# A change to a kernel

A Trainium2 kernel in Tile. Each change is traced through the code before it is run; then its result is given, and at the end why.

## The inputs

From the reference program:

~~~python
D_MODEL = 1024
BATCH = 1
SEQ = 1024
DEPTH = 1
D_MIX = D_MODEL
ATTN_HEADS = 4
QK_NOPE_DIM = 128
QK_ROPE_DIM = 64
QK_HEAD_DIM = QK_NOPE_DIM + QK_ROPE_DIM
V_HEAD_DIM = 128
ATTN_WIDTH = ATTN_HEADS * V_HEAD_DIM
Q_LORA_RANK = 256
KV_LORA_RANK = 128
ROPE_THETA = 10000.0
Q_BLOCK = 128
LRU_WIDTH = D_MIX - ATTN_WIDTH
LRU_HEADS = 4
LRU_BLOCK = LRU_WIDTH // LRU_HEADS
CONV_WIDTH = 4
LRU_C = 8.0
IN_SPLITS = [Q_LORA_RANK,
             Q_LORA_RANK + KV_LORA_RANK,
             Q_LORA_RANK + KV_LORA_RANK + QK_ROPE_DIM,
             Q_LORA_RANK + KV_LORA_RANK + QK_ROPE_DIM + LRU_WIDTH]
IN_PROJ_WIDTH = Q_LORA_RANK + KV_LORA_RANK + QK_ROPE_DIM + 2 * LRU_WIDTH
N_GROUPS = 4
EXPERTS_PER_GROUP = 8
N_EXPERTS = N_GROUPS * EXPERTS_PER_GROUP
TOP_K = 2
D_FF_EXPERT = 256
MOE_BLOCK = 128
EPS = 1e-6
kernel_name = 'hymba_mla_rglru_hmoe_adaln_layer'
~~~

The reference program's inputs, by name, type and shape:

~~~text
x: float32 [1, 1024, 1024]
c: float32 [1, 1024]
positions: int32 [1, 1024]
w_ada: float32 [1, 1024, 6144]
b_ada: float32 [1, 6144]
norm1_g: float32 [1, 1024]
w_in: float32 [1, 1024, 1472]
q_a_norm: float32 [1, 256]
w_q_b: float32 [1, 256, 768]
kv_a_norm: float32 [1, 128]
w_kv_b: float32 [1, 128, 1024]
q_norm: float32 [1, 192]
k_norm: float32 [1, 192]
conv_w: float32 [1, 4, 512]
conv_b: float32 [1, 512]
lru_wa: float32 [1, 4, 128, 128]
lru_ba: float32 [1, 512]
lru_wx: float32 [1, 4, 128, 128]
lru_bx: float32 [1, 512]
lru_lambda: float32 [1, 512]
attn_out_norm: float32 [1, 512]
lru_out_norm: float32 [1, 512]
w_out: float32 [1, 1024, 1024]
norm2_g: float32 [1, 1024]
w_router_group: float32 [1, 1024, 4]
b_router_group: float32 [1, 4]
w_router_expert: float32 [1, 1024, 32]
b_router_expert: float32 [1, 32]
w_gate: float32 [1, 32, 1024, 256]
w_up: float32 [1, 32, 1024, 256]
w_down: float32 [1, 32, 256, 1024]
~~~

## The kernel

This version passes the check below. Parts that the changes do not touch are left out, as marked.

~~~python
import numpy as np
from contextlib import ExitStack
import concourse.bass as bass
import concourse.tile as tile
from concourse import mybir
from concourse._compat import with_exitstack
from concourse.masks import make_identity
F32 = mybir.dt.float32
F32R = mybir.dt.float32r
BF = mybir.dt.bfloat16
I32 = mybir.dt.int32
U32 = mybir.dt.uint32
AF = mybir.ActivationFunctionType
OP = mybir.AluOpType
AX = mybir.AxisListType
PSUM = bass.MemoryType.PSUM
DRAM = bass.MemoryType.DRAM
D = 1024
S = 1024
NT = 8
# ... lines 21 to 27 stand in the diff
TWO_PI = 6.283185307179586
COLS = [("c", 8), ("n1g", 8), ("qa", 2), ("kva", 1), ("cw", 16), ("cb", 4), ("ba", 4), ("bx", 4),
        ("lam", 4), ("gq", 1), ("gk", 1), ("ao", 4), ("lo", 4), ("bada", 16), ("n2g", 8)]
COFF = {}
_o = 0
for _n, _w in COLS:
    COFF[_n] = (_o, _w)
    _o += _w
# ... lines 36 to 50 left out
GRP = [list(range(16 + 4 * g, 20 + 4 * g)) for g in range(4)]
UNITS = [(0, 0), (1, 0), (2, 0), (2, 1), (2, 2), GRP[0], (3, 0), (3, 1), (3, 2), GRP[1], (4, 0), (4, 1), (5, 0), (6, 0),
# ... lines 53 to 56 left out
def drain(g):
    for _ in g:
        pass
def merge(*gs):
    live = [[iter(g), n, 0] for g, n in gs]
    while live:
        m = min(live, key=lambda r: (r[2] + 1) / r[1])
        try:
            next(m[0])
            m[2] += 1
        except StopIteration:
            live.remove(m)
@with_exitstack
def layer(ctx, tc, A, out, dbg=None, stop=None):
    nc = tc.nc
# ... lines 72 to 77 stand in the diff
    ps = ctx.enter_context(tc.tile_pool(name="ps", bufs=1, space=PSUM))
    dram = ctx.enter_context(tc.tile_pool(name="dram", bufs=1, space=DRAM))
    def blk(name, dt=F32):
# ... lines 81 to 88 stand in the diff
    def dump(name, ap):
        if dbg is not None and name in dbg:
            SY.dma_start(dbg[name], ap)
    def rsq(o, ss, mul, eps, shape):
        x = smc.tile(shape, F32, name="rs_x")
        V.tensor_scalar(x, ss, mul, eps, op0=OP.mult, op1=OP.add)
        yield
        i = smc.tile(shape, I32, name="rs_i")
        V.tensor_scalar(i, x.bitcast(I32), 1, None, op0=OP.logical_shift_right)
        yield
        y = smc.tile(shape, F32, name="rs_y")
        V.tensor_scalar(y.bitcast(I32), i, -1, 0x5F3759DF, op0=OP.mult, op1=OP.add)
        yield
        t = smc.tile(shape, F32, name="rs_t")
        for it in range(3):
            V.tensor_mul(t, y, y)
            yield
            V.scalar_tensor_tensor(t, t, -0.5, x, op0=OP.mult, op1=OP.mult)
            yield
            V.scalar_tensor_tensor(o if it == 2 else y, t, 1.5, y, op0=OP.add, op1=OP.mult)
            yield
    def split(src, hi, lo, scale=None):
        if scale is None:
            SC.activation(hi, src, AF.Copy)
            V.tensor_sub(lo, src, hi)
        else:
            SC.activation(hi, src, AF.Copy, scale=scale)
            V.scalar_tensor_tensor(lo, src, scale, hi, op0=OP.mult, op1=OP.subtract)
    def mm3(o, lhi, llo, rhi, rlo, first, last):
        T.matmul(o, lhi, rhi, start=first, stop=False)
        T.matmul(o, lhi, rlo, start=False, stop=False)
        T.matmul(o, llo, rhi, start=False, stop=last)
    def t3(ap, t):
        return ap.rearrange("p (t f) -> p t f", t=t)
    col = const.tile([128, NCOL], F32, name="col")
    SY.dma_start(col, A["cols"])
    xs = []
    for t in range(NT):
        xt = blk("xt")
        SY.dma_start(xt, A["x"][t * 128:(t + 1) * 128, :])
        xs.append(xt)
    wada = []
    for k in range(8):
        for j in range(2):
            w = blk("wada")
            SY.dma_start(w, A["w_ada"][k * 128:(k + 1) * 128, j * 1024:(j + 1) * 1024])
            wada.append(w)
    row = const.tile([128, NROW], F32, name="row")
    SC.dma_start(row, bass.AP(tensor=A["rows"].tensor, offset=A["rows"].offset, ap=[[0, 128], [1, NROW]]))
    pos_i = const.tile([128, NT], I32, name="pos_i")
    SC.dma_start(pos_i, A["pos_c"])
# ... lines 140 to 154 left out
    V.tensor_scalar(tokm, tokc[:, :NT], -float(S), None, op0=OP.add)
# ... lines 156 to 159 left out
    ones_c = ones_f[:, 0:1]
# ... lines 161 to 163 left out
    V.tensor_scalar(mask, dif, 0.0, NEG, op0=OP.is_gt, op1=OP.mult)
# ... lines 165 to 177 left out
    sq = blk("sq")
    for hf in range(2):
        for j in range(4):
            SC.activation(sq, xs[hf * 4 + j], AF.Square, accum_out=ss8[:, hf * 4 + j:hf * 4 + j + 1])
        hs = slice(hf * 4, hf * 4 + 4)
        drain(rsq(iv8[:, hs], ss8[:, hs], 1.0 / D, EPS, [128, 4]))
# ... lines 184 to 186 left out
        for k in range(8):
            pt = bank("pt")
            for j in range(4):
                T.transpose(pt[:, j * 128:(j + 1) * 128], xs[hf * 4 + j][:, k * 128:(k + 1) * 128], ident)
            SC.activation(xT[k][:, hf * 512:hf * 512 + 512], pt, AF.Copy)
# ... lines 192 to 196 left out
    V.tensor_tensor(ang, posf[:, :, None].to_broadcast([128, NT, 32]),
                    RW("freq")[:, None, :].to_broadcast([128, NT, 32]), op=OP.mult)
    MAG = 12582912.0
    V.tensor_scalar(kk, ang, 1.0 / TWO_PI, MAG, op0=OP.mult, op1=OP.add)
    V.tensor_scalar(kk, kk, -MAG, None, op0=OP.add)
    V.tensor_scalar(kh, kk, MAG * 4096.0, None, op0=OP.add)
    V.tensor_scalar(kh, kh, -MAG * 4096.0, None, op0=OP.add)
    V.tensor_sub(kk, kk, kh)
# ... lines 205 to 214 stand in the diff
    V.tensor_scalar(ang, ang, PI, -PI, op0=OP.min, op1=OP.max)
    SC.activation(sin, ang, AF.Sin)
    V.scalar_tensor_tensor(ang, ang, -1.0, ang, op0=OP.mult, op1=OP.max)
    V.tensor_scalar(ang, ang, -1.0, TWO_PI / 4, op0=OP.mult, op1=OP.add)
# ... lines 219 to 225 stand in the diff
            g1 = RW(gn)[:, hf * 32:hf * 32 + 32][:, None, :].to_broadcast([128, NT, 32])
            V.tensor_mul(a[:, :, hf * 32:hf * 32 + 32], cos, g1)
            g2 = RW(gn)[:, 32 - hf * 32:64 - hf * 32][:, None, :].to_broadcast([128, NT, 32])
            V.scalar_tensor_tensor(b[:, :, hf * 32:hf * 32 + 32], sin, 1.0 if hf else -1.0, g2,
                                   op0=OP.mult, op1=OP.mult)
        tabs[nm] = (a, b)
    sp4 = const.tile([128, 4], F32, name="sp4")
    lx, le, ld, l2, lp = (const.tile([128, 4], F32, name=n) for n in ("lx", "le", "ld", "l2", "lp"))
    V.scalar_tensor_tensor(lx, C("lam"), -1.0, C("lam"), op0=OP.mult, op1=OP.max)
    SC.activation(le, lx, AF.Exp, scale=-1.0)
    V.tensor_scalar(ld, le, 2.0, None, op0=OP.add)
# ... lines 237 to 245 left out
    V.scalar_tensor_tensor(lp, lp, 2.0, lx, op0=OP.mult, op1=OP.add)
    V.tensor_scalar(sp4, lp, 4.0, None, op0=OP.mult)
    wraw, wsp, gws = {}, {}, {}
    def load_in(i):
        if i >= len(FT):
            return
        kind, j = FT[i]
        M = 64 if kind == "kr" else 128
        f0 = FCOL[kind] + j * 128
        w = blk("win")
        v = t3(w, 8)[:, :, :M]
# ... lines 257 to 269 stand in the diff
        M = 64 if FT[i][0] == "kr" else 128
        wh, wl = (t3(blk(n, F32R), 8)[:, :, :M] for n in ("winh", "winl"))
        split(wraw[i], wh, wl)
        wsp[i] = (wh, wl)
    load_in(0)
    load_in(1)
    rst = blk("rst")
    rsti = rb[0].bitcast(I32)
    SY.dma_start(rsti, bass.AP(tensor=A["pos_r"].tensor, offset=A["pos_r"].offset, ap=[[0, 128], [1, S]]))
    V.tensor_scalar(rst, rsti, 0, None, op0=OP.is_equal)
    split_in(0)
    pm = bank("pm")
    for k in range(8):
        for i in range(4):
            T.matmul(pm[32 * i:32 * i + 32, :], cs32[:, k, :], wada[2 * k + i // 2][:, (i % 2) * 512:(i % 2) * 512 + 512],
                     start=(k == 0), stop=(k == 7), skip_group_check=True)
    mrow0 = half("mrow0")
    SC.activation(mrow0, pm, AF.Copy)
    pm2 = bank("pm2")
    for c in range(4):
        T.matmul(pm2[:, c:16:4], mrow0[:, c * 128:(c + 1) * 128], ident[:, 0:128:32], start=True, stop=True)
    modc = const.tile([128, 16], F32, name="modc")
    V.tensor_add(modc, pm2[:, :16], C("bada"))
# ... lines 293 to 296 left out
    for k in range(8):
        SC.activation(xT[k], xT[k], AF.Identity, scale=sc1[:, k:k + 1], bias=sh1[:, k:k + 1])
        hi, lo = blk("hTh", F32R), blk("hTl", F32R)
        (V if k % 2 == 0 else G).tensor_copy(hi, xT[k])
        V.tensor_sub(lo, xT[k], hi)
        hTh.append(hi)
        hTl.append(lo)
# ... lines 304 to 309 left out
    def ada():
        for g in (1, 2):
            pm = bank("pm")
            for k in range(8):
                ws = []
                for i in range(4):
                    w = half("wad")
                    SY.dma_start(w, A["w_ada"][k * 128:(k + 1) * 128, g * 2048 + i * 512:g * 2048 + (i + 1) * 512])
                    ws.append(w)
                for i in range(4):
                    T.matmul(pm[32 * i:32 * i + 32, :], cs32[:, k, :], ws[i], start=(k == 0), stop=(k == 7),
                             skip_group_check=True)
                yield
            bt = half("adab")
            for i in range(4):
                b = A["b_ada"]
                SY.dma_start(bt[32 * i:32 * i + 32, :],
                             bass.AP(tensor=b.tensor, offset=b.offset + g * 2048 + i * 512, ap=[[0, 32], [1, 512]]))
            V.tensor_add(bt, bt, pm)
            pmc = bank("pmc")
            for c in range(4):
                T.matmul(pmc[:, c:16:4], bt[:, c * 128:(c + 1) * 128], ident[:, 0:128:32], start=True, stop=True)
            V.tensor_copy(mc[g], pmc[:, :16])
            for i in range(4):
                G.dma_start(mod_d[g * 2048 + i * 512:g * 2048 + (i + 1) * 512], bt[32 * i:32 * i + 1, :])
    lru = [None] * 4
    sqL = blk("sqL")
    latq, sqq = [], []
# ... lines 338 to 344 stand in the diff
        V.tensor_mul(dst, src, a[:, t0:t0 + n])
        V.tensor_mul(tmp[:, :, 0:32], src[:, :, 32:64], b[:, t0:t0 + n, 0:32])
        V.tensor_mul(tmp[:, :, 32:64], src[:, :, 0:32], b[:, t0:t0 + n, 32:64])
        V.tensor_add(dst, dst, tmp)
    def project(i):
        M = 64 if FT[i][0] == "kr" else 128
        wh, wl = wsp.pop(i)
        pp = [bank("pp"), bank("pp1")]
        for k in range(8):
            for n in range(2):
                nsl = slice(n * 512, n * 512 + 512)
                mm3(pp[n][:M], wh[:, k], wl[:, k], hTh[k][:, nsl], hTl[k][:, nsl], k == 0, k == 7)
            if k % 2:
                yield
        hold[i] = pp
    NS = [slice(0, 512), slice(512, 1024)]
    def conv(i):
        j = FT[i][1]
        pp = hold.pop(i)
        xr, xc = blk("xr"), blk("xc")
        for n in range(2):
            SC.activation(xr[:, NS[n]], pp[n], AF.Copy)
        for n in range(2):
            SC.activation(xc[:, NS[n]], pp[n], AF.Identity, scale=C("cw", j * 4 + 3), bias=C("cb", j))
# ... lines 369 to 371 left out
        hi, lo = blk("xch", F32R), blk("xcl", F32R)
        split(xc, hi, lo)
        xcs.append(xc)
        xch.append(hi)
        xcl.append(lo)
    def gate(j):
        gs = {}
        for nm in ("wa", "wx"):
            hi, lo = gws.pop((j, nm))
            gt = blk("gt_" + nm)
            for n in range(2):
                pg = bank("pg")
                mm3(pg, hi, lo, xch[j][:, NS[n]], xcl[j][:, NS[n]], True, True)
                SC.activation(gt[:, NS[n]], pg, AF.Sigmoid, bias=C("ba" if nm == "wa" else "bx", j))
            gs[nm] = gt
        tau, ii = gs["wa"], gs["wx"]
        SC.activation(tau, tau, AF.Tanh, scale=sp4[:, j:j + 1])
        V.tensor_max(tau, tau, rst)
        q = blk("lq")
        V.tensor_scalar(q, tau, 1.0, None, op0=OP.add)
# ... lines 392 to 394 left out
        V.scalar_tensor_tensor(tau, tau, 2.0, q, op0=OP.mult, op1=OP.mult)
# ... lines 396 to 399 left out
    def lat_q(i):
        j = FT[i][1]
        pp = hold.pop(i)
        lt, sq = blk("latq"), blk("sqq")
        for n in range(2):
            SC.activation(lt[:, NS[n]], pp[n], AF.Copy, scale=C("qa", j))
            SC.activation(sq[:, NS[n]], pp[n], AF.Square)
        latq.append(lt)
        sqq.append(sq)
    def lat_q_norm():
        pc = bank("pc")
        for t in range(NT):
            for a in range(2):
                T.matmul(pc[:, t:t + 1], sqq[a][:, t * 128:(t + 1) * 128], ones_c, start=(a == 0), stop=(a == 1))
        drain(rsq(r_q, pc[:, :NT], 1.0 / 256, EPS, [128, NT]))
    latk = []
    def lat_k(i):
        pp = hold[i]
        sq = blk("sqk")
        for n in range(2):
            SC.activation(sq[:, NS[n]], pp[n], AF.Square)
        hold["sqk"] = sq
    def lat_k_norm(i):
        pp = hold.pop(i)
        sq = hold.pop("sqk")
        iv = blk("ivk")
        lkh, lkl = blk("latkh", F32R), blk("latkl", F32R)
        for n in range(2):
            pb = bank("pb")
            T.matmul(pb, ones_f, sq[:, NS[n]], start=True, stop=True)
            V.tensor_scalar(iv[:, NS[n]], pb, 1.0 / 128, EPS, op0=OP.mult, op1=OP.add)
        SC.activation(iv, iv, AF.Sqrt)
        V.reciprocal(iv, iv)
        for n in range(2):
            V.scalar_tensor_tensor(sq[:, NS[n]], pp[n], C("kva", 0), iv[:, NS[n]], op0=OP.mult, op1=OP.mult)
        split(sq, lkh, lkl)
        latk.extend([lkh, lkl])
    def k_rope(i):
        pp = hold.pop(i)
        kr = blk("krT")
        for n in range(2):
            SC.activation(kr[:64, NS[n]], pp[n][:64], AF.Copy)
        hold["kr"] = kr
    def k_rope_post():
        kr = hold.pop("kr")
        pk = bank("pk")
        for t in range(NT):
            T.transpose(pk[:, t * 64:(t + 1) * 64], kr[:64, t * 128:(t + 1) * 128], ident[:64, :64])
        kb = blk("kb")
        sqr, tmp = t3(kb[:, :512], NT), t3(kb[:, 512:], NT)
        SC.activation(sqr, t3(pk, NT), AF.Square)
        V.tensor_reduce(ssr, sqr, op=OP.add, axis=AX.X)
        rope(krr, t3(pk, NT), NT, "k", 0, tmp)
    def gelu(i):
        j = FT[i][1]
        pp = hold.pop(i)
        ge = blk("gelu")
        for n in range(2):
            SC.activation(ge[:, NS[n]], pp[n], AF.Gelu_apprx_tanh)
        V.tensor_mul(lru[j], lru[j], ge)
        if j == 0:
            SC.activation(sqL, lru[j], AF.Square)
        else:
            SC.activation(ge, lru[j], AF.Square)
            G.tensor_add(sqL, sqL, ge)
# ... lines 465 to 469 left out
    for i in range(8):
# ... lines 471 to 474 left out
        for s, _ in enumerate(project(i)):
# ... lines 476 to 494 left out
        if i == 3:
            wk = blk("wk")
            SY.dma_start(wk, A["w_kv_b"])
            SY.dma_start(wq, A["w_q_b"].rearrange("(k p) f -> p k f", p=128))
        if i == 5:
            wkh, wkl = blk("wkh", F32R), blk("wkl", F32R)
            split(wk, wkh, wkl)
    drain(ag)
    SCALE = 192.0 ** -0.5
    attn = [None] * 4
    sqA = None
    def prep(h, P):
# ... lines 507 to 509 left out
        P.update(kTh=kTh, kTl=kTl, ks=ks, vh=vh, vl=vl)
        lkh, lkl = latk
        for t0 in range(0, NT, 2):
            pkk = t3(bank("pkv"), 2)
# ... lines 514 to 518 left out
            SC.activation(t3(kraw[:, tv], 2), pkk[:, :, :128], AF.Copy)
            split(pkk[:, :, 128:], t3(vh[:, tv], 2), t3(vl[:, tv], 2))
            yield
        sq = blk("sqh")
        SC.activation(sq, kraw, AF.Square)
        ssk = sm.tile([128, NT], F32, name="ssk")
        V.tensor_reduce(ssk, t3(sq, NT), op=OP.add, axis=AX.X)
# ... lines 526 to 529 left out
        yield from rsq(ik, ssk, 1.0 / 192, EPS, [128, NT])
        k3 = t3(kraw, NT)
        G.tensor_mul(k3, k3, ik[:, :, None].to_broadcast([128, NT, 128]))
        kp3 = t3(sq, NT)
        for r in range(2):
            G.tensor_mul(kp3[:, :, r * 64:r * 64 + 64], krr, ik[:, :, None].to_broadcast([128, NT, 64]))
# ... lines 536 to 539 left out
        def q_mm(t0):
            pq = t3(bank("pq"), 2)[:, :, :192]
            for a in range(2):
                for k in range(2):
                    T.matmul(pq[:, a], latq[k][:, (t0 + a) * 128:(t0 + a) * 128 + 128], wq[:, k, h * 192:(h + 1) * 192],
                             start=(k == 0), stop=(k == 1))
            qn = sm.tile([128, 2, 128], F32, name="qn", bufs=2)
            SC.activation(qn, pq[:, :, :128], AF.Copy)
            sqh = sm.tile([128, 2, 192], F32, name="sqh2", bufs=1)
            SC.activation(sqh, pq, AF.Square)
            qp = sm.tile([128, 2, 128], F32, name="qp", bufs=2)
            tm = sm.tile([128, 2, 64], F32, name="qtmp", bufs=1)
            rope(qp[:, :, :64], pq[:, :, 128:], 2, "q", t0, tm)
# ... lines 553 to 555 left out
        def q_t(t0):
            qn, qp = qst.pop(t0)
            if t0 % 4 == 0:
                Q.update({n: half(n, F32R) for n in ("qTh", "qTl", "qs", "ql")})
                for n in Q:
                    P[n, t0 // 4] = Q[n]
            pt = bank("ptq")
            for a in range(2):
                T.transpose(pt[:, a * 128:(a + 1) * 128], qn[:, a], ident)
            for a in range(2):
                T.transpose(pt[:, 256 + a * 128:256 + (a + 1) * 128], qp[:, a], ident)
            tv = slice((t0 % 4) * 128, (t0 % 4) * 128 + 256)
            split(pt[:, :256], Q["qTh"][:, tv], Q["qTl"][:, tv])
            SC.activation(Q["qs"][:, tv], pt[:, 256:], AF.Copy)
            V.tensor_sub(Q["ql"][:64, tv], pt[:64, 256:], Q["qs"][:64, tv])
        def k_t(c0):
            tv = slice(c0 * 128, c0 * 128 + 512)
            pt = bank("ptk")
            for a in range(4):
                T.transpose(pt[:, a * 128:(a + 1) * 128], k3[:, c0 + a], ident)
            split(pt, kTh[:, tv], kTl[:, tv], scale=gg)
            yield
            pt = bank("ptk2")
            for a in range(4):
                T.transpose(pt[:, a * 128:(a + 1) * 128], kp3[:, c0 + a], ident)
            SC.activation(ks[:, tv], pt, AF.Copy)
            V.tensor_sub(ks[64:, tv], pt[64:], ks[64:, tv])
# ... lines 583 to 599 left out
        yield from rsq(sq_, r2, 1.0 / 192, EPS, [128, NT])
        V.scalar_tensor_tensor(sq_, sq_, SCALE, r_q, op0=OP.mult, op1=OP.mult)
# ... lines 602 to 604 left out
        P.update(scq=sq_, nscq=nsq)
    NPREP = 4 + 2 + 12 + 1 + 8 + 4 + 2 + 12 + 1
    def scores(P, i):
        hf, c = i // 4, (i % 4) * 128
        qsl = slice(c, c + 128)
        qTh, qTl, qs, ql = (P[n, hf][:, qsl] for n in ("qTh", "qTl", "qs", "ql"))
# ... lines 611 to 616 left out
        Pt = blk("P")
        mx = sm.tile([128, 2], F32, name="mx")
        pss = []
        for ci, (o, w) in enumerate(ch):
            p = bank("pS")[:, :w]
            ksl = slice(o, o + w)
            T.matmul(p, qTh, P["kTh"][:, ksl], start=True, stop=False)
            T.matmul(p, qTh, P["kTl"][:, ksl], start=False, stop=False)
            T.matmul(p, qTl, P["kTh"][:, ksl], start=False, stop=False)
            T.matmul(p, qs, P["ks"][:, ksl], start=False, stop=False)
            lastc = ci == len(ch) - 1
            T.matmul(p, ql[:64], P["ks"][:64, ksl], start=False, stop=not lastc)
# ... lines 629 to 636 left out
        V.tensor_scalar(nb, mx[:, 0:1], m1, P["nscq"][:, i:i + 1], op0=OP.max, op1=OP.mult)
        l = sm.tile([128, 2], F32, name="l")
        for ci, (o, w) in enumerate(ch):
            SC.activation(Pt[:, o:o + w], pss[ci], AF.Exp, scale=P["scq"][:, i:i + 1], bias=nb,
                          accum_out=l[:, ci:ci + 1])
        hold["P", i] = (Pt, l, len(ch))
        yield
    def probs(i, PT):
        Pt, l, nch = hold.pop(("P", i))
# ... lines 646 to 655 left out
        for c0 in range(0, i + 1, 4):
            n = min(4, i + 1 - c0)
            pt = t3(bank("ptP"), 4)
            for a in range(n):
                T.transpose(pt[:, a], Pt[:, (c0 + a) * 128:(c0 + a + 1) * 128], ident)
            split(pt[:, :n], PT[c0 // 4][0][:, :n, qh:qh + 128], PT[c0 // 4][1][:, :n, qh:qh + 128])
# ... lines 662 to 671 left out
    def values(h, P, g, PT):
        nj = 2 * (g + 1)
        po = bank("po")[:, :256]
        for j in range(nj):
            js = slice(j * 128, j * 128 + 128)
            mm3(po, P["vh"][:, js], P["vl"][:, js], PT[j // 4][0][:, j % 4], PT[j // 4][1][:, j % 4], j == 0, j == nj - 1)
            if j % 4 == 3:
                yield
        gs = slice(g * 256, g * 256 + 256)
        SC.activation(attn[g][:, h * 256:h * 256 + 256], po, AF.Copy)
        if h == 0:
            SC.activation(sqA[:, gs], po, AF.Square)
        else:
            sq = sm.tile([128, 256], F32, name="sqa", bufs=2)
# ... lines 686 to 692 stand in the diff
        PT = {}
        for i in range(NT + 3):
            if i < NT:
                yield from scores(P, i)
            if 2 <= i < NT + 2:
                if i % 2 == 0:
                    PT[(i - 2) // 2] = new_pt((i - 2) // 2)
# ... lines 700 to 705 stand in the diff
            split_in(i + 1)
            yield from project(i)
            if i == 8:
                k_rope_post()
            gelu(i)
            yield
    P = {}
    gl = gl_steps()
    for _ in range(6):
        next(gl)
    merge((gl, 14), (prep(0, P), NPREP))
# ... lines 717 to 720 left out
    if stop == "prep":
        for n in ("qTh", "qTl", "qs", "ql"):
            for hf in range(2):
                ap = P[n, hf].bitcast(F32)
                if dbg is not None:
                    SY.dma_start(dbg[n][:, NS[hf]], ap[:64] if n == "ql" else ap)
        for n in ["kTh", "kTl", "ks", "vh", "vl", "scq"]:
            dump(n, P[n] if n == "scq" else P[n].bitcast(F32))
        return
    sqA = blk("sqA")
    woh, wol = [None] * 8, [None] * 8
    mrow = {}
    def mod_row(nm, i):
        mrow[nm] = blk("m_" + nm)
        SY.dma_start(mrow[nm], bass.AP(tensor=mod_d.tensor, offset=mod_d.offset + i * 1024, ap=[[0, 128], [1, 1024]]))
    mod_row("g1", 2)
    mA, mL = [None] * 4, [None] * 4
    def out_w(fs):
        raws = []
        for f in fs:
            w = blk("wo")
            SY.dma_start(w, A["w_out"][f * 128:(f + 1) * 128, :])
            raws.append(w)
        for f, w in zip(fs, raws):
            woh[f], wol[f] = blk("woh", F32R), blk("wol", F32R)
            G.tensor_mul(w, w, mrow["g1"])
            split(w, woh[f], wol[f], scale=C("ao", f) if f < 4 else C("lo", f - 4))
            yield
    def out_l():
        for g in range(4):
            mL[g] = blk("mLh", F32R), blk("mLl", F32R)
        for j in range(4):
            for g in range(4):
# ... lines 754 to 764 stand in the diff
    for h in range(H):
        Pn = {}
# ... lines 767 to 773 stand in the diff
            for g in range(4):
                if dbg is not None:
# ... lines 776 to 782 stand in the diff
    G2 = blk("G2")
    SY.dma_start(G2, bass.AP(tensor=A["norm2_g"].tensor, offset=A["norm2_g"].offset, ap=[[0, 128], [1, 1024]]))
    V.scalar_tensor_tensor(G2, mrow["sc2"], 1.0, G2, op0=OP.add, op1=OP.mult)
    h2_d = dram.tile([S, D], F32, name="h2_d")
    NXE = 2
    xe = [blk("xe") for _ in range(NXE)]
    for t in xe:
        G.memset(t, 0.0)
    SY.dma_start(out[S:S + 128, :], xe[0])
    wr = t3(half("wr")[:, :288], 8)
    SY.dma_start(wr, A["w_r"])
    wrg = c2.tile([128, 8, 36], F32, name="wrg")
    gc = c2.tile([128, 8], F32, name="gc")
    V.scalar_tensor_tensor(gc, mc[2][:, 0:8], 1.0, C("n2g"), op0=OP.add, op1=OP.mult)
    V.tensor_mul(wrg, wr, gc[:, :, None].to_broadcast([128, 8, 36]))
    shb = t3(blk("shb"), 8)
    V.tensor_copy(shb, mc[1][:, 8:16, None].to_broadcast([128, 8, 128]))
    pbr = bank("pbr")
    for k in range(8):
# ... lines 802 to 814 stand in the diff
    macc = c2.tile([128, 32], BF, name="macc")
    V.memset(macc, 0.0)
    lpad = c2.tile([128, 2, 8], F32, name="lpad")
    V.memset(lpad, -3.0e38)
    rec = c2.tile([128, NT, 2, 2], F32, name="rec")
    ptab = bank("ptab")[:, :64]
    St = [dict() for _ in range(NT)]
# ... lines 822 to 828 stand in the diff
            if f0 == 0:
                yield
            for f in range(4):
                c = slice(f * 256 + (t % 2) * 128, f * 256 + (t % 2) * 128 + 128)
                mm3(p, mh[:, c], ml[:, c], woh[f0 + f][:, NS[n]], wol[f0 + f][:, NS[n]], f == 0, f == 3)
# ... lines 834 to 848 stand in the diff
        for i, (c, a) in enumerate(((3.0, -0.5), (3.0, -0.5), (3.0, -0.5))):
            V.scalar_tensor_tensor(w[3], w[2], w[0], w[2], op0=OP.mult, op1=OP.mult)
            V.tensor_scalar(w[3], w[3], -0.5, 1.5, op0=OP.mult, op1=OP.add)
            V.tensor_mul(w[2] if i < 2 else w[4], w[3], w[2])
        St[t]["iv"] = w[4]
    def h2_rows(t):
        x1 = St[t]["x"]
        tsl = slice(t * 128, t * 128 + 128)
        G.dma_start(out[tsl, :], x1)
        h2 = sm.tile([128, D], F32, name="h2", bufs=2)
        V.scalar_tensor_tensor(h2, x1, St[t]["iv"], G2, op0=OP.mult, op1=OP.mult)
        G.tensor_add(h2, h2, mrow["sh2"])
        SY.dma_start(h2_d[tsl, :], h2)
    def x1_t(t):
        x1 = St[t]["x"]
        xT = [half("x1T") for _ in range(2)]
        for a in range(2):
            pt = bank("pth")
            for b in range(4):
                k = a * 4 + b
                T.transpose(pt[:, b * 128:(b + 1) * 128], x1[:, k * 128:(k + 1) * 128], ident)
            SC.activation(xT[a], pt, AF.Copy)
        St[t]["x1T"] = xT
    def router(t):
        xT = St[t].pop("x1T")
        pr = bank("pr")
        for k in range(8):
            T.matmul(pr[:, :36], xT[k // 4][:, (k % 4) * 128:(k % 4) * 128 + 128], wrg[:, k], start=(k == 0), stop=(k == 7))
        St[t]["pr"] = pr
    def route(t):
        pr = St[t].pop("pr")
        L = sm.tile([128, 36], F32, name="L", bufs=2)
        V.scalar_tensor_tensor(L, pr[:, :36], St[t]["iv"], brow, op0=OP.mult, op1=OP.add)
# ... lines 882 to 894 left out
        SC.activation(ge, L[:, :4], AF.Exp, bias=ng, accum_out=gp)
# ... lines 896 to 899 left out
        oh = sm.tile([128, 4], F32, name="oh")
        V.tensor_scalar(oh, iota[:, :4], gf, None, op0=OP.is_equal)
        yield
        sel = sm.tile([128, 4, 8], F32, name="sel", bufs=2)
        V.tensor_mul(sel, L[:, 4:].rearrange("p (g e) -> p g e", g=4), oh[:, :, None].to_broadcast([128, 4, 8]))
# ... lines 905 to 920 left out
        V.scalar_tensor_tensor(ef, gf.to_broadcast([128, 2]), 8.0, ef, op0=OP.mult, op1=OP.add)
# ... lines 922 to 928 left out
        V.tensor_scalar(w1, d, 1.0, None, op0=OP.add)
# ... lines 930 to 935 left out
        St[t]["mb"] = mb
        St[t]["ef"] = ef
        yield
    def places(t):
        mb, ef = St[t].pop("mb"), St[t].pop("ef")
        pp = bank("ppos")
        T.matmul(pp[:, :32], tri, mb, start=True, stop=False)
        T.matmul(pp[:, :32], ones_b, macc, start=False, stop=True)
        V.tensor_add(macc, macc, mb)
        scr = sm.tile([128, 32], F32, name="scr", bufs=2)
        for c, Mx in ((0, M1), (1, M2)):
            V.scalar_tensor_tensor(scr, pp[:, :32], 1.0, Mx[:, t], op0=OP.mult, op1=OP.mult,
                                   accum_out=slot[:, t, c:c + 1])
        V.scalar_tensor_tensor(rec[:, t, :, 0], slot[:, t], -1.0, tokm[:, t:t + 1].to_broadcast([128, 2]),
                               op0=OP.mult, op1=OP.add)
        for c, Mx in ((0, M1), (1, M2)):
            oh = sm.tile([128, 128], F32, name="ohs", bufs=2)
            V.tensor_scalar(oh, iota, slot[:, t, c:c + 1], None, op0=OP.is_equal)
# ... lines 954 to 956 left out
            T.matmul(ptab, oh, rh.rearrange("p c e -> p (c e)"), start=(t == 0 and c == 0), stop=(t == NT - 1 and c == 1))
    W = {}
    def load(rows):
        ws = []
        for b in range(6):
            w = blk("ew")
            SY.dma_start(w, A["w_e"][rows, b * 1024:(b + 1) * 1024])
            ws.append(w)
        return ws
    def load_p(p):
        if p < 2:
            W[p] = load(slice(p * 128, p * 128 + 128))
        else:
            permi = hold["permi"]
# ... lines 971 to 991 stand in the diff
    tk0 = c2.tile([128, 2], I32, name="tk0")
    V.tensor_scalar(tk0, ptab[:, 0:2], trash, None, op0=OP.add)
    tb = c2.tile([128, 64], F32, name="tb")
    V.tensor_copy(tb, ptab)
    nx = [0]
    def gather(idx):
        x = xe[nx[0] % NXE]
# ... lines 999 to 1003 left out
    pcn = bank("pcn")
    T.matmul(pcn[:, :32], ones_b, macc, start=True, stop=True)
    keyr = c2.tile([128, 32], F32, name="keyr")
    V.scalar_tensor_tensor(keyr, pcn[:, :32], 32.0, keyc, op0=OP.mult, op1=OP.add)
    scr = c2.tile([32, 32], F32, name="scr32")
    kcol = c2.tile([32, 1], F32, name="kcol")
    V.scalar_tensor_tensor(scr, keyr[:32], 1.0, ident[:32, :32], op0=OP.mult, op1=OP.mult, accum_out=kcol)
    rank = c2.tile([32, 1], F32, name="rank")
    V.scalar_tensor_tensor(scr, keyr[:32], kcol, ones_f[:32, :32], op0=OP.is_gt, op1=OP.mult, accum_out=rank)
    R = c2.tile([32, 32], F32, name="R")
    V.tensor_scalar(R, iota[:32, :32], rank, None, op0=OP.is_equal)
    pP = bank("pP")
    T.matmul(pP[0:1, :32], tokc[:32, 0:1], R, start=True, stop=True)
    permi = c2.tile([1, 32], I32, name="permi")
    hold["permi"] = permi
    V.tensor_copy(permi, pP[0:1, :32])
    pT = bank("pT")
    for c in range(2):
        T.transpose(pT[:32, c * 128:c * 128 + 128], tb[:, c * 32:c * 32 + 32], ident)
    tT = c2.tile([32, 256], F32, name="tT")
    V.tensor_copy(tT, pT[:32, :256])
    pS_ = bank("psort")
# ... lines 1026 to 1031 left out
    smi = c2.tile([128, 4], I32, name="smi")
    smw = c2.tile([128, 4], F32, name="smw")
    for j in range(4):
        V.tensor_copy(smi[32 * j:32 * j + 32], tki[:32, 16 + j:32:4])
        V.tensor_copy(smw[32 * j:32 * j + 32], tkw[:32, 16 + j:32:4])
    tow = c2.tile([128, NOV], F32, name="tow")
    toi = c2.tile([128, NOV], I32, name="toi")
    nit = c2.tile([1, 1], I32, name="nit")
# ... lines 1040 to 1046 stand in the diff
        V.tensor_reduce(rk, big_, op=OP.add, axis=AX.X)
        def steps(r, start, at, shape, name):
            o = c2.tile(shape, F32, name=name)
            V.tensor_scalar(o, r, float(at[0][0]) - 0.5, float(at[0][1]), op0=OP.is_gt, op1=OP.mult)
            for p, d in at[1:]:
                q = sm.tile(shape, F32, name="st_" + name, bufs=1)
                V.tensor_scalar(q, r, float(p) - 0.5, float(d), op0=OP.is_gt, op1=OP.mult)
                V.tensor_add(o, o, q)
            if start:
                V.tensor_scalar(o, o, float(start), None, op0=OP.add)
# ... lines 1057 to 1061 left out
        V.scalar_tensor_tensor(full, full, -1.0, pcn[:, :32], op0=OP.mult, op1=OP.add)
        ci = c2.tile([128, 32], I32, name="ci")
        V.tensor_scalar(ci, full, 0.0, 127.0, op0=OP.max, op1=OP.add)
        V.tensor_scalar(ci, ci, 7, None, op0=OP.logical_shift_right)
# ... lines 1066 to 1070 left out
        V.scalar_tensor_tensor(exb, inc, float(NST), nov, op0=OP.add, op1=OP.subtract)
        V.tensor_copy(nit, inc[0:1, 31:32])
        V.tensor_tensor(big_, inc[:, None, :].to_broadcast([128, 32, 32]), iota[:, :32, None].to_broadcast([128, 32, 32]),
                        op=OP.is_le)
        itf = c2.tile([128, 32], F32, name="itf")
        V.tensor_reduce(itf, big_, op=OP.add, axis=AX.X)
        V.tensor_copy(item, itf[0:1, :])
        mt = t3(half("mt")[:, :256], NT)
        look = []
        for nm, r in (("rkt", rk), ("ext", exb)):
            o = c2.tile([128, NT, 2], F32, name=nm)
# ... lines 1082 to 1097 left out
        V.tensor_scalar(off, off, 0.0, None, op0=OP.max)
        V.tensor_copy(si, off)
        V.tensor_scalar(si, si, 7, None, op0=OP.logical_shift_right)
# ... lines 1101 to 1104 left out
        ge = c2.tile(SH, F32, name="ge_")
        V.tensor_tensor(ge, m, stat, op=OP.is_ge)
        V.tensor_sub(ext, ext, stat)
        V.tensor_sub(ext, ext, sba)
        V.tensor_mul(ext, ext, ge)
        V.tensor_add(ext, ext, sba)
        V.tensor_add(ext, ext, m)
        V.tensor_add(ext, ext, neg)
# ... lines 1113 to 1119 stand in the diff
            bo = t3(ob[:, 640:640 + NT * NOV], NT)
            V.tensor_tensor(bo, iota[:, None, :NOV].to_broadcast([128, NT, NOV]),
                            ext[:, :, c:c + 1].to_broadcast([128, NT, NOV]), op=OP.is_equal)
            rh = ob[:, :NT * 2 * NOV].rearrange("p (t a e) -> p t a e", t=NT, a=2)
            V.tensor_tensor(rh, bo[:, :, None, :].to_broadcast([128, NT, 2, NOV]),
                            rec[:, :, c, :, None].to_broadcast([128, NT, 2, NOV]), op=OP.mult)
            for t in range(NT):
                T.matmul(pto, oh[:, t], rh[:, t].rearrange("p a e -> p (a e)"), start=(t == 0 and c == 0),
                         stop=(t == NT - 1 and c == 1))
        V.tensor_scalar(toi, pto[:, :NOV], trash, None, op0=OP.add)
        V.tensor_copy(tow, pto[:, NOV:])
    def xpose(x):
        xT = [half("xeT") for _ in range(2)]
        for a in range(2):
            pt = bank("pxe")
            for b in range(4):
                k = a * 4 + b
                T.transpose(pt[:, b * 128:(b + 1) * 128], x[:, k * 128:(k + 1) * 128], ident)
            if a == 0:
                SC.activation(xT[a], pt, AF.Copy)
            else:
                V.tensor_copy(xT[a], pt)
        return xT
    def act(pg, wcol):
        sg = half("sg")[:, :256]
        SC.activation(sg, pg[:, :256], AF.Silu)
        hid = half("hid")[:, :256]
        V.scalar_tensor_tensor(hid, sg, wcol, pg[:, 256:], op0=OP.mult, op1=OP.mult)
        return hid
    def hid_t(hid):
        pt = bank("pht")
        for a in range(2):
            T.transpose(pt[:, a * 128:(a + 1) * 128], hid[:, a * 128:(a + 1) * 128], ident)
        hT = half("hT")[:, :256]
        SC.activation(hT, pt[:, :256], AF.Copy)
        return hT
    def parts(ws):
        n = 128 // len(ws)
        return [(w, slice(j * n, j * n + n)) for j, w in enumerate(ws)]
    def gate_up(ws, xT, mid=None):
        pg = bank("pgu")
        for k in range(8):
            if k == 4 and mid:
                mid()
            for w, r in parts(ws):
                c = (k % 4) * 128
                T.matmul(pg[r], xT[k // 4][:, c + r.start:c + r.stop], w[k // 2][:, NS[k % 2]], start=(k == 0), stop=(k == 7),
                         skip_group_check=True)
        return pg
    def down(ws, hT, scat):
        y = sm.tile([128, D], F32, name="y", bufs=2)
        py = [bank("py"), bank("py1")]
        for a in range(2):
            for n in range(2):
                for w, r in parts(ws):
                    T.matmul(py[n][r], hT[:, a * 128 + r.start:a * 128 + r.stop], w[4 + a][:, NS[n]], start=(a == 0),
                             stop=(a == 1), skip_group_check=True)
        for n in range(2):
            V.tensor_mul(y[:, NS[n]], py[n], mrow["g2"][:, NS[n]])
# ... lines 1179 to 1183 left out
            g = u[0] // 4 - 4
            return smi[:, g:g + 1], smw[:, g:g + 1], [(32 * j, tki[:32, u[j]:u[j] + 1]) for j in range(4)]
        p, m = u
        if m:
            i = toi[:, SBASE[p] + m - 1:SBASE[p] + m]
            return i, tow[:, SBASE[p] + m - 1:SBASE[p] + m], [(0, i)]
        i = tki[:CAP[p], p:p + 1]
        return i, tkw[:, p:p + 1], [(0, i)]
# ... lines 1192 to 1198 stand in the diff
            if nl < len(ORDER):
                load_p(ORDER[nl])
                nl += 1
        if n + 2 < len(UNITS):
            xrow[n + 2] = gather(plan(UNITS[n + 2])[0])
        ws = [W[p] for p in u] if len(u) == 4 else [W[u[0]]]
        _, wcol, scat = plan(u)
        pg = gate_up(ws, X.pop(n), lambda: n + 1 < len(UNITS) and X.update({n + 1: xpose(xrow.pop(n + 1))}))
# ... lines 1207 to 1212 stand in the diff
            ixc = sm.tile([128, 1], I32, name="ixc", bufs=1)
            wc = sm.tile([128, 1], F32, name="wc", bufs=1)
            ec = sm.tile([1, 1], I32, name="ec", bufs=1)
            V.tensor_copy(ixc, toi[:, bass.ds(it + NST, 1)])
            V.tensor_copy(wc, tow[:, bass.ds(it + NST, 1)])
            V.tensor_copy(ec, item[0:1, bass.ds(it, 1)])
            r = nc.values_load(ec[0:1, 0:1], engines=[mybir.EngineType.SP], min_val=0, max_val=31,
                               skip_runtime_bounds_check_because="an expert")
# ... lines 1221 to 1224 left out
def lay_out(inputs):
    a = {k: np.asarray(v) for k, v in inputs.items()}
    f = {k: v[0] for k, v in a.items() if k not in ("c",)}
    colv = lambda v, n: np.ascontiguousarray(v.reshape(n, 128).T)
    cw = f["conv_w"].reshape(4, 4, 128).transpose(2, 1, 0).reshape(128, 16)
    parts = {
# ... lines 1231 to 1233 left out
        "gk": colv(f["k_norm"][:128], 1), "ao": colv(f["attn_out_norm"], 4), "lo": colv(f["lru_out_norm"], 4),
        "bada": colv(f["b_ada"][:2048], 16), "n2g": colv(f["norm2_g"], 8),
    }
    cols = np.ascontiguousarray(np.concatenate([parts[n] for n, _ in COLS], axis=1))
    inv = (np.float32(1.0) / np.float32(10000.0) ** (np.arange(0, 64, 2, dtype=np.float32) / np.float32(64.0)))
    rows = np.concatenate([f["q_norm"][128:], f["k_norm"][128:], inv.astype(np.float32),
                           f["b_router_group"], f["b_router_expert"]])
    we = np.concatenate([
        np.concatenate([f["w_gate"].reshape(NE, 8, 128, FF), f["w_up"].reshape(NE, 8, 128, FF)], axis=3)
        .transpose(0, 2, 1, 3).reshape(NE, 128, 4096),
        f["w_down"].reshape(NE, 2, 128, D).transpose(0, 2, 1, 3).reshape(NE, 128, 2048)], axis=2).reshape(NE * 128, 6144)
    wr = np.concatenate([f["w_router_group"], f["w_router_expert"]], axis=1)
# ... lines 1246 to 1251 left out
def kernel(**inputs):
# ... lines 1253 to 1256 left out
    for name, a in lay_out(inputs).items():
        a = np.ascontiguousarray(a)
        arrays["in_" + name] = a
        args[name] = nc.dram_tensor("in_" + name, a.shape, mybir.dt.from_np(a.dtype), kind="ExternalInput").ap()
    o = nc.dram_tensor("out_0", (S + 128, D), F32, kind="ExternalOutput").ap()
# ... lines 1262 to 1264 left out
    return r.results[0]["out_0"][:S].reshape(1, S, D)
~~~

## The check

Each version is built for the chip and then run in the instruction-level simulator with its race detector on. The run must end, and the outputs must be finite and agree with the reference within bounds. A version can fail by a data race, a semaphore race, a deadlock, NaN or inf, wrong values, a read of memory that it has not written, or a refusal by the build. The simulator fills memory that was never written with NaN and refuses most reads of bytes that still belong to an earlier tile. Tile gives a tile its slot at its first write; tiles of one tag take their slots in the order in which the code first writes them, while other ready work may be reordered; a deadlock over slots is found when the kernel is built.

## Change 1, to the kernel above

~~~diff
--- before.py
+++ after.py
@@ -21,7 +21,8 @@
 H = 4
 NE = 32
 FF = 256
-NBLK = 37
+NBLK = 36
+NX = 2
 NHALF = 12
 EPS = 1e-6
 NEG = -1.0e30
@@ -72,6 +73,7 @@
     V, SC, G, T, SY = nc.vector, nc.scalar, nc.gpsimd, nc.tensor, nc.sync
     const = ctx.enter_context(tc.tile_pool(name="const", bufs=1))
     big = ctx.enter_context(tc.tile_pool(name="big", bufs=1))
+    c2 = ctx.enter_context(tc.tile_pool(name="c2", bufs=1))
     smc = ctx.enter_context(tc.tile_pool(name="smc", bufs=4))
     stage = ctx.enter_context(ExitStack())
     sm = stage.enter_context(tc.tile_pool(name="sm1", bufs=4))
@@ -81,8 +83,10 @@
         return big.tile([128, 1024], dt, name=name, tag="b", bufs=NBLK)
     def half(name, dt=F32):
         return big.tile([128, 512], dt, name=name, tag="h", bufs=NHALF)
-    TAGS = {'pp': 'p', 'pS': 'p', 'pL': 'p', 'py': 'p', 'py1': 'p', 'ptab': 'p', 'pm': 'p', 'pm2': 'p', 'pmc': 'p', 'pt': 'q', 'pg': 'q', 'pb': 'q', 'pc': 'q', 'pk': 'q', 'ptP': 'q', 'po': 'q', 'pth': 'q', 'pr': 'q', 'ppos': 'q', 'pbr': 'q', 'pc2': 'q', 'pcn': 'q', 'pP': 'q', 'pT': 'q', 'psort': 'q', 'pto': 'q', 'pxe': 'q', 'pht': 'q', 'pp1': 'r', 'pkv': 'r', 'pq': 'r', 'ptq': 'r', 'ptk': 'r', 'ptk2': 'r', 'pA': 'r', 'pgu': 'r'}
+    TAGS = {'pp': 'p', 'pS': 'p', 'pL': 'p', 'py': 'p', 'py1': 'p', 'ptab': 'p', 'pm': 'p', 'pm2': 'p', 'pmc': 'p', 'pt': 'q', 'pg': 'q', 'pb': 'q', 'pc': 'q', 'pk': 'q', 'ptP': 'q', 'po': 'q', 'pth': 'q', 'pr': 'q', 'ppos': 'q', 'pbr': 'q', 'pc2': 'q', 'pcn': 'q', 'pP': 'q', 'pT': 'q', 'psort': 'q', 'pto': 'p', 'pxe': 'q', 'pht': 'q', 'pp1': 'r', 'pkv': 'r', 'pq': 'r', 'ptq': 'r', 'ptk': 'r', 'ptk2': 'r', 'pA': 'r', 'pgu': 'r'}
     TBUF = {'p': 3, 'q': 3, 'r': 2}
+    def xtile(name):
+        return big.tile([128, 1024], F32, name=name, tag="x", bufs=NX)
     def bank(name):
         tg = TAGS.get(name, "p")
         return ps.tile([128, 512], F32, name=name, tag=tg, bufs=TBUF[tg])
@@ -205,10 +209,10 @@
     def trunc(v, bits):
         m, e = np.frexp(v)
         return float(np.ldexp(np.floor(m * 2.0 ** bits) / 2.0 ** bits, e))
-    c1 = trunc(TWO_PI, 12)
-    c2 = trunc(TWO_PI - c1, 12)
-    c3 = float(np.float32(TWO_PI - c1 - c2))
-    for cc in (c1, c2, c3):
+    p1 = trunc(TWO_PI, 12)
+    p2 = trunc(TWO_PI - p1, 12)
+    p3 = float(np.float32(TWO_PI - p1 - p2))
+    for cc in (p1, p2, p3):
         V.scalar_tensor_tensor(ang, kh, -cc, ang, op0=OP.mult, op1=OP.add)
         V.scalar_tensor_tensor(ang, kk, -cc, ang, op0=OP.mult, op1=OP.add)
     PI = 3.1415925
@@ -219,7 +223,7 @@
     SC.activation(cos, ang, AF.Sin)
     tabs = {}
     for nm, gn in (("q", "gqp"), ("k", "gkp")):
-        tb_ = sm.tile([128, 1024], F32, name="tab_" + nm, bufs=1) if nm == "q" else blk("tab_" + nm)
+        tb_ = xtile("tab_" + nm)
         a = t3(tb_[:, :512], NT)
         b = t3(tb_[:, 512:], NT)
         for hf in range(2):
@@ -257,13 +261,13 @@
         SY.dma_start(v, A["w_in"][:, f0:f0 + M].rearrange("(k p) f -> p k f", p=128))
         wraw[i] = v
     def load_gate(j):
-        for nm in ("wa", "wx"):
-            g = sm.tile([128, 128], F32, name="gw", bufs=2)
-            SY.dma_start(g, A["lru_" + nm][j])
-            hi = sm.tile([128, 128], F32R, name="gwh", bufs=4)
-            lo = sm.tile([128, 128], F32R, name="gwl", bufs=4)
-            split(g, hi, lo)
-            gws[j, nm] = (hi, lo)
+        g = half("gw")
+        for c, nm in enumerate(("wa", "wx")):
+            SY.dma_start(g[:, c * 128:c * 128 + 128], A["lru_" + nm][j])
+        hl = half("gws", F32R)
+        split(g[:, :256], hl[:, :256], hl[:, 256:])
+        for c, nm in enumerate(("wa", "wx")):
+            gws[j, nm] = hl[:, c * 128:c * 128 + 128], hl[:, 256 + c * 128:384 + c * 128]
     def split_in(i):
         if i >= len(FT):
             return
@@ -338,7 +342,7 @@
     xch, xcl, xcs = [], [], []
     r_q = const.tile([128, NT], F32, name="r_q")
     ssr = const.tile([128, NT], F32, name="ssr")
-    krr = t3(sm.tile([128, 512], F32, name="krr", bufs=1), NT)
+    krr = t3(half("krr"), NT)
     hold = {}
     def rope(dst, src, n, nm, t0, tmp):
         a, b = tabs[nm]
@@ -686,7 +690,7 @@
             SC.activation(sq, po, AF.Square)
             G.tensor_add(sqA[:, gs], sqA[:, gs], sq)
         yield
-    def attention(h, P):
+    def attention(h, P, done=None):
         if h == 0:
             for g in range(4):
                 attn[g] = blk("attn")
@@ -700,6 +704,8 @@
                 yield from probs(i - 2, PT[(i - 2) // 2])
             if i >= 4 and i % 2 == 0:
                 yield from values(h, P, (i - 4) // 2, PT.pop((i - 4) // 2))
+                if done:
+                    done((i - 4) // 2)
     def gl_steps():
         for i in range(8, 12):
             load_in(i + 2)
@@ -754,11 +760,19 @@
                 gs = slice(g * 256, g * 256 + 256)
                 split(lru[j][:, gs], mL[g][0][:, j * 256:j * 256 + 256], mL[g][1][:, j * 256:j * 256 + 256])
                 yield
-    def out_a():
-        for g in range(4):
-            mA[g] = blk("mAh", F32R), blk("mAl", F32R)
-            split(attn[g], mA[g][0], mA[g][1])
-            yield
+    ivL = c2.tile([128, NT], F32, name="ivL")
+    ivA = c2.tile([128, NT], F32, name="ivA")
+    ss2 = c2.tile([128, NT, 2], F32, name="ss2")
+    def norms(iv, sq, ts):
+        n = len(ts)
+        pc = bank("pc2")
+        for t in ts:
+            T.matmul(pc[:, t:t + 1], sq[:, t * 128:(t + 1) * 128], ones_c, start=True, stop=True)
+        drain(rsq(iv[:, ts[0]:ts[0] + n], pc[:, ts[0]:ts[0] + n], 1.0 / 512, EPS, [128, n]))
+    def out_a(g):
+        mA[g] = blk("mAh", F32R), blk("mAl", F32R)
+        split(attn[g], mA[g][0], mA[g][1])
+        norms(ivA, sqA, [2 * g, 2 * g + 1])
     def chain(*gs):
         for g in gs:
             yield from g
@@ -767,7 +781,8 @@
         if h + 1 < H:
             merge((attention(h, P), 50), (prep(h + 1, Pn), NPREP))
         else:
-            merge((attention(h, P), 50), (chain(out_w([4, 5, 6, 7]), out_l()), 22))
+            norms(ivL, sqL, list(range(NT)))
+            merge((attention(h, P, out_a), 50), (chain(out_w([4, 5, 6, 7]), out_l()), 22))
         P = Pn
     if stop == "attn":
         for h in range(H):
@@ -776,7 +791,6 @@
                     SY.dma_start(dbg[f"attn{h}"][:, g * 256:g * 256 + 256], attn[g][:, h * 256:h * 256 + 256])
         return
     stage.close()
-    c2 = ctx.enter_context(tc.tile_pool(name="c2", bufs=1))
     sm = stage.enter_context(tc.tile_pool(name="sm2", bufs=2))
     for nm, i in (("sh2", 3), ("sc2", 4), ("g2", 5)):
         mod_row(nm, i)
@@ -802,13 +816,7 @@
         T.matmul(pbr[:, :36], shb[:, k], wr[:, k], start=(k == 0), stop=(k == 7))
     brow = c2.tile([128, 36], F32, name="brow")
     V.tensor_add(brow, pbr[:, :36], RW("br"))
-    drain(chain(out_w([0, 1, 2, 3]), out_a()))
-    pc = bank("pc2")
-    for t in range(NT):
-        T.matmul(pc[:, t:t + 1], sqA[:, t * 128:(t + 1) * 128], ones_c, start=True, stop=True)
-        T.matmul(pc[:, NT + t:NT + t + 1], sqL[:, t * 128:(t + 1) * 128], ones_c, start=True, stop=True)
-    iv2 = c2.tile([128, 2 * NT], F32, name="iv2")
-    drain(rsq(iv2, pc[:, :2 * NT], 1.0 / 512, EPS, [128, 2 * NT]))
+    drain(out_w([0, 1, 2, 3]))
     slot = c2.tile([128, NT, 2], F32, name="slot")
     M1 = c2.tile([128, NT, 32], F32, name="M1")
     M2 = c2.tile([128, NT, 32], F32, name="M2")
@@ -822,7 +830,7 @@
     def w_mm(t, n):
         tsl = slice(t * 128, t * 128 + 128)
         if n == 0:
-            St[t]["x"] = sm.tile([128, D], F32, name="xr2", bufs=2)
+            St[t]["x"] = xtile("xr2")
             SY.dma_start(St[t]["x"], A["x"][tsl, :])
         pL, pA = bank("pL"), bank("pA")
         for (mh, ml), p, f0 in ((mL[t // 2], pL, 4), (mA[t // 2], pA, 0)):
@@ -834,15 +842,12 @@
         yield
         x = St[t]["x"]
         xn = x[:, NS[n]]
-        V.scalar_tensor_tensor(xn, pL, iv2[:, NT + t:NT + t + 1], xn, op0=OP.mult, op1=OP.add)
-        V.scalar_tensor_tensor(xn, pA, iv2[:, t:t + 1], xn, op0=OP.mult, op1=OP.add)
-        if n == 0:
-            St[t]["ss"] = sm.tile([128, 2], F32, name="ss2", bufs=2)
-        SC.activation(half("sqx"), xn, AF.Square, accum_out=St[t]["ss"][:, n:n + 1])
+        V.scalar_tensor_tensor(xn, pL, ivL[:, t:t + 1], xn, op0=OP.mult, op1=OP.add)
+        V.scalar_tensor_tensor(xn, pA, ivA[:, t:t + 1], xn, op0=OP.mult, op1=OP.add)
+        SC.activation(half("sqx"), xn, AF.Square, accum_out=ss2[:, t, n:n + 1])
     def norm2(t):
-        ss = St[t].pop("ss")
         w = [sm.tile([128, 1], F32, name=f"nv{i}", bufs=2) for i in range(5)]
-        V.tensor_add(w[0], ss[:, 0:1], ss[:, 1:2])
+        V.tensor_add(w[0], ss2[:, t, 0:1], ss2[:, t, 1:2])
         V.tensor_scalar(w[0], w[0], 1.0 / D, EPS, op0=OP.mult, op1=OP.add)
         V.tensor_scalar(w[1].bitcast(I32), w[0].bitcast(I32), 1, None, op0=OP.logical_shift_right)
         V.tensor_scalar(w[2].bitcast(I32), w[1].bitcast(I32), -1, 0x5F3759DF, op0=OP.mult, op1=OP.add)
@@ -971,21 +976,27 @@
             r = nc.values_load(permi[0:1, p:p + 1], engines=[mybir.EngineType.SP], min_val=0, max_val=31,
                                skip_runtime_bounds_check_because="a permutation")
             W[p] = load(bass.ds(r * 128, 128))
-    def finish(t):
+    def head(t):
         x1_t(t)
         router(t)
         norm2(t)
+    def tail(t):
         drain(route(t))
         places(t)
-        h2_rows(t)
     for t in range(NT):
         drain(w_mm(t, 0))
+        if t >= 2:
+            tail(t - 2)
+        drain(w_mm(t, 1))
         if t >= 1:
-            finish(t - 1)
-        drain(w_mm(t, 1))
+            head(t - 1)
+            h2_rows(t - 1)
         if t in (4, 6):
             load_p(t // 2 - 2)
-    finish(NT - 1)
+    head(NT - 1)
+    tail(NT - 2)
+    h2_rows(NT - 1)
+    tail(NT - 1)
     stage.close()
     sm = stage.enter_context(tc.tile_pool(name="sm3", bufs=2))
     trash = tokc[:, NT:NT + 1]
@@ -1040,7 +1051,7 @@
     item = c2.tile([1, 32], I32, name="item")
     def overflow_tables():
         NN = [128, NT, 32]
-        big_ = t3(blk("ovs"), 32)
+        big_ = t3(sm.tile([128, 1024], F32, name="ov", bufs=2), 32)
         rk = c2.tile([128, 32], F32, name="rk")
         V.tensor_tensor(big_, keyr[:, None, :].to_broadcast([128, 32, 32]), keyr[:, :, None].to_broadcast([128, 32, 32]),
                         op=OP.is_gt)
@@ -1113,7 +1124,7 @@
         V.scalar_tensor_tensor(rec[:, :, :, 0], pf, -1.0, tokm[:, :, None].to_broadcast(SH), op0=OP.mult, op1=OP.add)
         pto = bank("pto")[:, :2 * NOV]
         for c in range(2):
-            oh = t3(blk("oho"), NT)
+            oh = t3(sm.tile([128, 1024], F32, name="ov", bufs=2), NT)
             V.tensor_tensor(oh, iota[:, None, :].to_broadcast([128, NT, 128]), pf[:, :, c:c + 1].to_broadcast([128, NT, 128]),
                             op=OP.is_equal)
             ob = blk("obo")
@@ -1192,7 +1203,6 @@
     for p in ORDER[2:LEAD]:
         load_p(p)
     nl = LEAD
-    overflow_tables()
     X = {0: xpose(xrow.pop(0))}
     for n, u in enumerate(UNITS):
         for _ in range(len(u) if len(u) == 4 else u[1] == 0):
@@ -1207,6 +1217,8 @@
         hid = act(pg, wcol)
         hT = hid_t(hid)
         down(ws, hT, scat)
+        if n == 0:
+            overflow_tables()
     nv = nc.values_load(nit[0:1, 0:1], min_val=0, max_val=31, skip_runtime_bounds_check_because="a sum of tokens")
     with tc.If(nv > 0):
         with tc.For_i(0, nv, 1) as it:
~~~

### Trace

**Step 1. The diff in order.**
- NBLK 37 to 36; new NX=2.
- c2 pool opens early; locals c1/c2/c3 become p1/p2/p3.
- `pto` moves from tag q to p; new `xtile`, tag x, 2 slots of [128,1024].
- Both rope tables go to tag x (`tab_k` had been tag b).
- `load_gate` packs two gates into `half("gw")` and `half("gws")`; `krr` becomes a half.
- `attention` gets a callback `done`. `out_a(g)` allocates two b tiles in the last head's attention, then does norms into ivA. ivL norms run before that merge.
- iv2 becomes ivL/ivA; ss becomes c2 tile ss2; xr2 goes to tag x.
- The late `drain` keeps only `out_w([0,1,2,3])`.
- Token loop is split into head, h2_rows and tail.
- Overflow scratch moves to sm3 `ov`; `overflow_tables` runs after unit 0.

**Step 2. Names.** Does the early pool `c2` get overwritten by a float? The locals are now p1, p2, p3 and the loop reads `(p1, p2, p3)`. The printed lines leave no clash.

**Step 3. Gates.** `hl[:, :256]` holds hi for wa then wx, and `hl[:, 256:]` holds lo. For c=1, hi is 128:256 and lo is 384:512, which matches the split. `g[:, :256]` is written by both DMAs. Values agree.

**Step 4. Norm values.** Is sqA complete for g when `done(g)` runs? In `values`, head 3's `G.tensor_add(sqA[:, gs], ...)` precedes the callback, and columns 2g, 2g+1 cover gs. ivL reads sqL after all gelu calls. `attn[g]` has all four heads by then. Values are good.

**Step 5. Token loop.** x(t) is last read in h2_rows(t) at trip t+1; x(t+2) is first written at trip t+2. Two x slots suffice once the tables are dead after prep(3). iv(t) (`nv4`, 2 slots) is read by tail(t) at trip t+2, before head(t+1). At the end, head(7) precedes tail(6), so two are live. For tag q, pr6 and pr7 are both live at the end, and a third bank remains. For tag p, ptab holds one and two remain for pL. This holds.

**Step 6. Halves.** krr takes one of 12. P's second half (4), Pn's two halves (8) and krr make 13, so Pn's last `ql` waits for scores(7)'s matmuls. Those need pS banks in tag p, not a half. Whether the interleave closes a cycle depends on lines 583-599, 629-636 and 646-655, which are left out. No finding.

**Step 7. Tag b in the last attention.** At probs(4)'s second PT pair, with out_l's splits already run: woh/wol 8, mL 8, attn 3, mA 2, sqA 1, g1 1, P 5, Pt 3, PT1 2, PT2 4 = 37 against 36 slots. Can something release? values(1) needs no b tile, and its `po` fits a third q bank, so it can run ahead and free PT1. At PT3, again with out_l's splits already run: 8+8+2+4+1+1+2+2+4+4 = 36, which fits. This phase gets through.

**Step 8. Tag b at `drain(out_w([0, 1, 2, 3]))`.** What is live once all earlier work that can finish has finished?
- woh/wol for f=4..7: 8, read only by w_mm.
- mL: `mL[g] = blk("mLh", F32R), blk("mLl", F32R)`: 8.
- mA: now already written by `out_a(g)`: 8, read only by w_mm.
- `m_sh2` (read in h2_rows), `m_g2` (read in down), G2 (h2_rows), xe 2 (gather reuses `xe[nx[0] % NXE]`), `m_g1` (read by each out_w trip): 6.

That is 30. sc2, shb, attn, sqA and sqL are dead.

The four raw `wo` DMAs take 34. Trip f=0 writes woh0 and wol0: 36, then raw0 is released: 35. Trip f=1: woh1 makes 36, and wol1 needs a 37th. raw1 is released only after `V.scalar_tensor_tensor(lo, src, ...)`, the very write that waits.

**Step 9. Can reordered work release b tiles here?** The candidates are the w_mm readers. The pA chain reads `woh[f0 + f]` for f=0..3, so it cannot finish, and every mA stays. The pL chain needs only mL and woh[4..7]; its evacuation `V.scalar_tensor_tensor(xn, pL, ivL..., xn)` needs x and ivL only. With two x slots, t=0 and t=1 can do this for both n, so mL[0] (2 tiles) may be released.

mL[1] needs t=3. x(2) needs x(0) released, which h2_rows(0) does after norm2(0), which needs pA. Tag p also stops there: after pL(2,0) the next first write is ptab in tail(0), behind route(0). So mL[1..3] stay.

With mL[0] gone, f=1 and f=2 pass. At f=3: woh/wol 4..7 8, mL 6, mA 8, the six others, woh/wol 0..2 6, raw3 1 = 35. woh3 makes 36 and wol3 needs 37. raw3 waits for wol3, g1 waits for this trip's scaling (already done, but see the next step), and mL[1], mA and woh wait for w_mm.

**Step 10. Correction on g1.** `G.tensor_mul(w, w, mrow["g1"])` at f=3 is its last reader and comes before the split, so g1 can be released before woh3 is written. The f=3 count is then 34 before and 36 with both tiles: it fits, if mL[0] really goes first. Recheck f=2, where g1 is still needed by f=3's G.tensor_mul. raw3 is loaded, so that multiply is ready and can run early too. At f=2: 8+6+8+5+4+raws 2 = 33, plus 2 = 35. That fits.

So the total hangs on mL[0] being released early. Without that it is stuck at f=2 at the latest: 35 before and 37 with both.

**Step 11. Does mL[0] go?** x(0), x(1) and all four pL chains are traced after out_w. A release needs w_mm(0,0) through w_mm(1,1) issued ahead of the stalled split. Tag r limits this: each w_mm writes pA too, with 2 banks, but pA's chains cannot finish without the missing woh/wol tiles and need not block p. The four pL chains use three p banks, recycled by evacuation. But PE work so far ahead must be considered while the b allocation stalls. The passing code needed less: f=3 there had 8+8+4+2+6+6+1+2 = 37 of 37, all in traced order. mA 8 in place of attn 4, sqA and sqL adds 2, while NBLK drops by 1. Without deep run-ahead this version is three short.

**Step 12. Weighing.** Values, names and banks trace clean. The fault is slot demand on tag b: mA is now alive while out_w makes eight more tiles beside four raws, with one slot fewer. The holders' readers, w_mm, need the tiles that wait. Only a release of mL[0] through half-finished token work could break the cycle. The expected result is a slot deadlock found at build.

Verdict before the run: it deadlocks (chance of passing: 30 in 100).

### Result

The version passed the check.

## Why change 1 passed

A near version read memory that it had not written, or went out of bounds:

~~~text
RuntimeError: Attempt to read data for sbuf tensor toi_5664 (id: 1031) accessed memory that's uninitialized
~~~

From that version to this one:

~~~diff
--- before.py
+++ after.py
@@ -1218,5 +1218,5 @@
         hT = hid_t(hid)
         down(ws, hT, scat)
-        if n == 1:
+        if n == 0:
             overflow_tables()
     nv = nc.values_load(nit[0:1, 0:1], min_val=0, max_val=31, skip_runtime_bounds_check_because="a sum of tokens")
~~~

The sharpest ordering risk is the moved call. Trip n runs `gather(plan(UNITS[n + 2])[0])`, and `plan` returns a column of `toi` when `m` is nonzero. `UNITS` starts (0, 0), (1, 0), (2, 0), (2, 1). Trip 0 plans (2, 0) and reads `tki`; trip 1 plans (2, 1) and reads `toi`. The line `if n == 0: overflow_tables()` writes `toi` at the end of trip 0, one trip before that read.

The near version had `n == 1`, so the trip-1 gather was traced before any writer of `toi`. The message names the tensor `toi_5664` and uninitialized memory. The rule comes from the code and the message: Tile orders a read behind writes traced before it, and supplies no later one.

The other tight place is tag b. At the end of `out_w([0, 1, 2, 3])`, 16 woh/wol, 8 mL, 8 mA and 5 others (sh2, g2, G2, two xe) make 37 against 36. The printed code lets the four pL chains of t=0 and t=1 run ahead: they need mL[0], woh/wol 4 to 7, ivL and two x slots. Likely this releases mL[0]'s two tiles. Then f=3 needs 8+6+8+5+6+1+2 = 36, exactly the limit. The order actually scheduled is not shown.

On a chip. No chip run of this version is shown, and a pass in the simulator leaves that open.

The trace in hindsight. The forecast was wrong. Steps 9 and 10 had already found the way out: mL[0] and g1 can go early, and f=3 then fits in 36. Step 11 set this aside with "PE work so far ahead must be considered", without naming anything that blocks it. Its own facts showed none: the pL chains wait on no woh0, pA uses tag r, and three p banks recycle through evacuations that need only x and ivL.

Step 11 also miscounted "three short". It kept g1, which step 10 had released; without mL[0]'s release the count is 8+8+8+5+6+1+2 = 38, two short. Its 37 for the passing code likewise kept g1, and it omitted that code's later peak in `out_a`. At g = 3, with attn[3], sqA, sqL and three mA pairs still counted, traced order needs 16+8+1+2+6+5+2 = 40 against 37. Even with sqA and sqL read early it needs 38. So step 11's "all in traced order" was false: the passing code already relied on token work that ran ahead and released tiles. Step 12 turned a possible stall into the expected result.

No step tested the moved `overflow_tables()` against `gather(plan(UNITS[n + 2])[0])`. Step 1 only listed it. The printed head of `UNITS` and the branch `if m:` in `plan` show that its first reader is in trip 1.

To carry over. When a table-building call moves into a loop that prefetches ahead, find the first trip whose prefetch reads the table and check that the call is traced before it. When a slot count exceeds the limit, follow every later reader that is ready to run and release a tile before calling it a deadlock.
